# A change to a kernel

A Trainium2 kernel in raw Bass. Each change is traced through the code before it is run; then its result is given, and at the end why.

## The inputs

From the reference program:

~~~python
D_MODEL = 1024
BATCH = 1
SEQ = 4096
DEPTH = 1
CHUNK = 64
D_MIX = D_MODEL
SB_HEADS = 8
SB_HEAD_DIM = 64
SB_WIDTH = SB_HEADS * SB_HEAD_DIM
LRU_WIDTH = D_MIX - SB_WIDTH
LRU_BLOCKS = 8
LRU_BLOCK_W = LRU_WIDTH // LRU_BLOCKS
CONV_W = 4
RG_C = 8.0
Q_BLOCK = 128
N_GROUPS = 4
EXPERTS_PER_GROUP = 8
N_EXPERTS = N_GROUPS * EXPERTS_PER_GROUP
TOP_K_FINE = 2
D_EXPERT = 512
EPS = 1e-6
IN_COLS = 3 * SB_WIDTH + 2 * LRU_WIDTH
kernel_name = "hymba_stickbreak_rglru_hiermoe"
_drawn_inputs = setup_inputs
def setup_inputs(seed: int = 0) -> dict:
    key = jax.random.key(seed)
    ks = jax.random.split(key, 24)
    f32 = jnp.float32
    nrm = lambda k, shp, fan: jax.random.normal(k, shp, f32) * (fan ** -0.5)
    u_dec = jax.random.uniform(ks[10], (LRU_WIDTH,), f32, 0.9, 0.999)
    a0 = u_dec ** (1.0 / RG_C)
    lam = jnp.log(a0) - jnp.log1p(-a0)
    return {
        "x": jax.random.normal(ks[0], (BATCH, SEQ, D_MODEL), f32),
        "norm1_g": 1.0 + 0.05 * jax.random.normal(ks[1], (D_MODEL,), f32),
        "w_in": nrm(ks[2], (D_MODEL, IN_COLS), D_MODEL),
        "conv_w": nrm(ks[3], (CONV_W, LRU_WIDTH), CONV_W),
        "conv_b": 0.02 * jax.random.normal(ks[4], (LRU_WIDTH,), f32),
        "w_rgate": nrm(ks[5], (LRU_BLOCKS, LRU_BLOCK_W, LRU_BLOCK_W), LRU_BLOCK_W),
        "b_rgate": 0.02 * jax.random.normal(ks[6], (LRU_WIDTH,), f32),
        "w_igate": nrm(ks[7], (LRU_BLOCKS, LRU_BLOCK_W, LRU_BLOCK_W), LRU_BLOCK_W),
        "b_igate": 0.02 * jax.random.normal(ks[8], (LRU_WIDTH,), f32),
        "lam": lam,
        "sb_norm_g": 1.0 + 0.05 * jax.random.normal(ks[9], (SB_WIDTH,), f32),
        "lru_norm_g": 1.0 + 0.05 * jax.random.normal(ks[11], (LRU_WIDTH,), f32),
        "w_out": nrm(ks[12], (D_MIX, D_MODEL), D_MIX),
        "norm2_g": 1.0 + 0.05 * jax.random.normal(ks[13], (D_MODEL,), f32),
        "w_group": nrm(ks[14], (D_MODEL, N_GROUPS), D_MODEL),
        "b_group": 0.01 * jax.random.normal(ks[15], (N_GROUPS,), f32),
        "w_fine": nrm(ks[16], (D_MODEL, N_EXPERTS), D_MODEL),
        "b_fine": 0.01 * jax.random.normal(ks[17], (N_EXPERTS,), f32),
        "w_e_gate": nrm(ks[18], (N_EXPERTS, D_MODEL, D_EXPERT), D_MODEL),
        "w_e_up": nrm(ks[19], (N_EXPERTS, D_MODEL, D_EXPERT), D_MODEL),
        "w_e_down": nrm(ks[20], (N_EXPERTS, D_EXPERT, D_MODEL), D_EXPERT),
        "final_g": 1.0 + 0.05 * jax.random.normal(ks[21], (D_MODEL,), f32),
    }
def setup_inputs(seed=0):
    import zlib
    import numpy as np
    out = dict(_drawn_inputs(seed))
    spreads = {}
    factors = {'b_rgate': 6.326, 'b_igate': 5.089, 'b_group': 58.7, 'b_fine': 5.428}
    for name, (base, spread) in spreads.items():
        noise = np.random.default_rng([zlib.crc32(name.encode()), seed]).standard_normal(out[name].shape)
        drawn = base * np.exp(spread * noise) if base else spread * noise
        out[name] = __import__('jax').numpy.asarray(drawn.astype(out[name].dtype))
    for name, factor in factors.items():
        out[name] = (out[name] * factor).astype(out[name].dtype)
    return out
~~~

## The kernel

This version passes the check below. Parts that the changes do not touch are left out, as marked.

~~~python
from contextlib import ExitStack
import numpy as np
import concourse.bass as bass
from concourse import mybir
F32 = mybir.dt.float32
F32R = mybir.dt.float32r
BF16 = mybir.dt.bfloat16
I32 = mybir.dt.int32
U32 = mybir.dt.uint32
ALU = mybir.AluOpType
ACT = mybir.ActivationFunctionType
AX = mybir.AxisListType
P = 128
D = 1024
S = 4096
DC = D // P
GT = 512
NG = S // GT
TT = GT // P
NT = S // P
HD = 64
# ... lines 22 to 29 left out
NGRP = 4
EPG = 8
NE = NGRP * EPG
DE = 512
FC = DE // P
TOPK = 2
MAX_TILES = S * TOPK // P + NE
WIDE = MAX_TILES + 2
MATRICES = 3
WM = D * DE // P
LEAD = 2
PIECES = 4
MASKED = -1e30
VALID, LATER = S, 2 * S
# ... lines 44 to 46 left out
    def sem(name):
        held.append(nc.alloc_semaphore(name))
        return held[-1]
# ... lines 50 to 54 left out
    sb = lambda name, shape, dt=F32, align=32: ctx.enter_context(nc.sbuf_tensor(name, shape, dt, align_bytes=align))
    ps = lambda name, shape, dt=F32: ctx.enter_context(nc.psum_tensor(name, shape, dt))
    return sb, ps, sem
def hold(engine, k, semaphore, value):
    engine.wait_ge(semaphore, value)
    engine.sem_inc(k.passed, 1)
# ... lines 61 to 64 left out
        self.nc, self.k, self.io = nc, k, io
# ... lines 66 to 81 left out
        with self.nc.allow_non_contiguous_dma(reason="4 KB, once"):
            sp.dma_start(self.k.g_norm1[:], self.io.norm1_g.rearrange("(c p) -> p c", p=P)).then_inc(self.gain_loaded, 16)
    def load_others(self, sp):
        k, io = self.k, self.io
        with self.nc.allow_non_contiguous_dma(reason="parameters of a few KB, once"):
# ... lines 87 to 95 left out
        self.nc, self.k, self.io = nc, k, io
# ... lines 97 to 103 left out
        self.tr = [ps(f"{tag}tr{i}", [P, 2, TT, HD]) for i in range(2)]
# ... lines 105 to 137 left out
    def transpose(self, pe, G, c):
        for cc in (c, c + 1):
            for t in range(TT):
                for half in range(2):
                    lanes = slice(half * HD, (half + 1) * HD)
                    last = self.nc.tensor.transpose(self.tr[half][:, cc % 2, t, :],
                                                    self.x[lanes, t, cc * P:(cc + 1) * P], self.k.ident[lanes, lanes])
        last.then_inc(self.transposed, 2)
    def half_of(self, rows, n):
        return rows[:, n // 2 * 2:n // 2 * 2 + 2, :].rearrange("p c (t half q) -> p half c t q", half=2, q=HD)[:, n % 2]
    def high(self, act, G, steps=range(DC)):
        for n in steps:
            act.wait_ge(self.transposed, G * DC + n // 2 * 2 + 2)
            self.nc.scalar.activation(self.half_of(self.hi, n), self.tr[n % 2][:], ACT.Copy).then_inc(self.hi_ready, 1)
    def low(self, dve, G, steps=range(DC)):
# ... lines 153 to 177 left out
    def __init__(self, nc, src, cols, raw, sem, tag, depth=2):
# ... lines 179 to 184 left out
    def __init__(self, nc, src, cols, sb, sem, tag, gain=None, ahead=None):
# ... lines 186 to 192 left out
    def load(self, sp, chunks=range(DC)):
# ... lines 194 to 199 left out
    def high(self, act, chunks=range(DC)):
        for c in chunks:
            act.wait_ge(self.arrived[c % self.depth], 16 * (c // self.depth + 1))
            self.nc.scalar.activation(self.hi[:, c, :], self.raw[:, c % self.depth, :], ACT.Copy,
                                      scale=self.factor(c)).then_inc(self.high_ready, 1)
# ... lines 205 to 221 left out
        self.nc, self.io, self.hi, self.lo, self.early, self.banks = nc, io, hi, lo, early, banks
# ... lines 223 to 250 left out
    def product(self, pe, odd, bank, weights, col, chunks, first=0, last=DC - 1):
# ... lines 252 to 267 left out
        sb, ps, sem = alloc(nc, outer)
        weights = SplitWeights(nc, io.w_in[:, 0:3 * W_SB], 3 * W_SB, sb, sem, "qkv_", gain=k.g_norm1)
# ... lines 270 to 474 left out
        sb, ps, sem = alloc(nc, outer)
        weights = SplitWeights(nc, io.w_in[:, 3 * W_SB:], 2 * W_LRU, sb, sem, "lru_", gain=k.g_norm1, ahead=ahead)
# ... lines 477 to 705 left out
                def link(instruction):
                    count[0] += 1
                    instruction.then_inc(step, 1)
                    dve.wait_ge(step, count[0])
# ... lines 710 to 762 left out
    rows = {0: NG - 1, NG - 1: 0}.get(G, G) if isinstance(G, int) else G
# ... lines 764 to 766 left out
def attention(nc, k, io, next_weights):
    units = [(G, c) for G in range(NG - 1, -1, -1) for c in range(G, -1, -1)]
    U = len(units)
    K = 4 * U
    SCORE_LEAD, TURN_LEAD = 8, 2
    scale = HD ** -0.5
    with ExitStack() as ctx:
        sb, ps, sem = alloc(nc, ctx)
# ... lines 775 to 778 left out
        later = sb("att_later", [P, GT])
        R = sb("att_R", [P, 3, TT, 2, GT + 2])
# ... lines 781 to 799 left out
        block = ctx.enter_context(nc.Block())
# ... lines 801 to 994 left out
        def _(dve):
            dve.sem_inc(stay_ready, 2)
            dve.sem_inc(scanned, 8)
            dve.sem_inc(av_done, 4)
            dve.sem_inc(out_copied, 2)
            for h in range(2):
                dve.sem_inc(rt_done[h], 12)
            dve.sem_inc(rt_copied, 1)
            nc.vector.memset(stay[:, :, :, GT:GT + 2], 1.0).then_inc(ones_set, 1)
# ... lines 1004 to 1009 stand in the diff
        weights = SplitWeights(nc, io.w_out, D, sb, sem, "mix_", gain=k.g_mix, ahead=raw_weights)
        with ExitStack() as ctx:
            sb, ps, sem = alloc(nc, ctx)
            RING = 4
            NR = NGRP + NE
# ... lines 1015 to 1024 left out
            h = sb("mix_h", [P, RING, D])
# ... lines 1026 to 1032 stand in the diff
            SELECT_STEPS = 21
            iota_made, select_step = sem("mix_iota_made"), sem("mix_select_step")
            rms, rinv = sb("mix_rms", [P, 2]), sb("mix_rinv", [P, 2])
            sum2, rms2, rinv2 = sb("mix_sum2", [P, 1]), sb("mix_rms2", [P, 1]), sb("mix_rinv2", [P, 1])
            half_out = [[ps(f"mix_out{half}{n}", [P, GT]) for n in range(2)] for half in range(2)]
# ... lines 1038 to 1043 stand in the diff
            hi_ready = sem("mix_hi_ready")
# ... lines 1045 to 1085 left out
            def _(sp):
# ... lines 1087 to 1092 left out
                sp.dma_start(g_norm2[:], io.norm2_g.unsqueeze(0).partition_broadcast(P)).then_inc(params, 16)
                with nc.allow_non_contiguous_dma(reason="router weights, once"):
                    sp.dma_start(w_router[:, :, 0:NGRP], io.w_group.rearrange("(c p) n -> p c n", p=P)).then_inc(params, 16)
# ... lines 1096 to 1101 stand in the diff
                sp_group(sp, NG - 2, False, False)
# ... lines 1103 to 1105 left out
            def select(dve, G):
                count = [0]
                V = nc.vector
                def link(instruction):
                    count[0] += 1
                    instruction.then_inc(select_step, 1)
                    dve.wait_ge(select_step, G * SELECT_STEPS + count[0] + 1)
# ... lines 1113 to 1116 left out
                g_dist = k.g_dist[:, bass.ds(G * TT * NGRP, TT * NGRP)].rearrange("p (t n) -> p t n", n=NGRP)
# ... lines 1118 to 1122 left out
                link(V.tensor_reduce(s_first[:], s_cand[:], AX.X, ALU.min))
                link(V.tensor_tensor(s_pen[:], s_cand[:], spread(s_first[:], NGRP), ALU.is_equal))
                link(V.tensor_scalar(s_pen[:], s_pen[:], -MASKED, MASKED, ALU.mult, ALU.add))
# ... lines 1126 to 1142 stand in the diff
                for t in range(RING):
# ... lines 1144 to 1147 left out
                    nc.gpsimd.tensor_tensor(sq2[:, t % 2, :, :], pairs[:, :, 0, :], pairs[:, :, 1, :], ALU.add).then_inc(sq2_ready, 1)
# ... lines 1149 to 1157 stand in the diff
                    for half in range(2):
                        lanes = slice(half * HD, (half + 1) * HD)
# ... lines 1160 to 1191 left out
            def pe_group(pe, G, first, last):
                for t in range(RING):
# ... lines 1194 to 1199 left out
                    for half in range(2):
                        for n in range(2):
                            pe.wait_ge((half_ready, h_ready)[half], T * 2 + n + 1)
                            for c in range(half * NP, half * NP + NP):
                                for m, (a, w) in enumerate(((hi, weights.hi), (lo, weights.hi), (hi, weights.lo))):
# ... lines 1205 to 1210 stand in the diff
                                                           stop=(c == half * NP + NP - 1 and m == 2))
                            end.then_inc((first_done, second_done)[half], 1)
                        if half == 0:
                            pe_transposes(pe, T - 1, (t - 1) % RING)
# ... lines 1215 to 1220 stand in the diff
                hold(pe, k, u2_ready, NT + 1)
                hold(pe, k, u2_t_ready, NT)
# ... lines 1223 to 1278 left out
            def dve_group(dve, G, first, last):
                for t in range(RING):
# ... lines 1281 to 1296 left out
                    for n in range(2):
                        cols = slice(n * GT, (n + 1) * GT)
                        dve.wait_ge(second_done, T * 2 + n + 1 + 2 * RING)
                        dve.wait_ge(half_ready, T * 2 + n + 3)
                        nc.vector.scalar_tensor_tensor(h[:, t, cols], half_out[1][n][:], rinv[:, 1:2], h[:, t, cols],
# ... lines 1302 to 1307 stand in the diff
                    dve.wait_ge(rinv2_ready, T + 2)
                    if first and t == 0:
                        dve.wait_ge(params, 48)
                    nc.vector.scalar_tensor_tensor(u2[:, t, :], h[:, t, :], rinv2[:], g_norm2[:],
# ... lines 1312 to 1317 stand in the diff
                                 (half_ready, 2), (h_ready, 2), (squared, 1), (rms2_ready, 1), (rinv2_ready, 1),
                                 (u2_ready, 1), (u2_t_ready, 1), (logits_done, 2), (logits_ready, 1)):
                    dve.sem_inc(s, start)
                dve.wait_ge(iota_made, 1)
                nc.vector.tensor_copy(k.iota[:], iota_i[:]).then_inc(select_step, 1)
# ... lines 1323 to 1328 left out
class ExpertWeights:
# ... lines 1330 to 1347 left out
    def high(self, act, m, e):
        act.wait_ge(self.loaded[m], e * 16 + 16)
        for i in range(PIECES):
            cols = slice(i * WM // PIECES, (i + 1) * WM // PIECES)
            self.nc.scalar.activation(self.hi[:, m, cols], self.raw[:, m, cols], ACT.Copy).then_inc(self.high_ready[m], 1)
    def low(self, engine, m, e, pieces=range(PIECES)):
        for i in pieces:
            cols = slice(i * WM // PIECES, (i + 1) * WM // PIECES)
            engine.wait_ge(self.high_ready[m], e * PIECES + i + 1)
            engine.tensor_tensor(self.lo[:, m, cols], self.raw[:, m, cols], f32(self.hi[:, m, cols]),
                                 ALU.subtract).then_inc(self.low_ready[m], 1)
    def passes(self, a_hi, a_lo, m, chunks, col):
        row = WM // self.chunks[m]
        for a, w in ((a_hi, self.hi), (a_lo, self.hi), (a_hi, self.lo)):
            for c in chunks:
                yield a, a[:, c, :], w[:, m, c * row + col:c * row + col + GT]
# ... lines 1364 to 1455 stand in the diff
            def link(instruction):
                count[0] += 1
                instruction.then_inc(step, 1)
                dve.wait_ge(step, count[0])
# ... lines 1460 to 1473 stand in the diff
            dve.wait_ge(ratio_ready, 1)
            link(V.tensor_scalar(denom[:], ratio[:], 1.0, None, ALU.add))
# ... lines 1476 to 1539 stand in the diff
        xg = sb("ex_xg", [P, D])
# ... lines 1541 to 1545 left out
        gate, up = ps("ex_gate", [P, DE]), ps("ex_up", [P, DE])
        h_tr = [ps(f"ex_h_tr{i}", [P, GT])[:, 0:2 * P] for i in range(2)]
        x_tr = [ps(f"ex_x_tr{i}", [P, GT]) for i in range(2)]
        down = [ps(f"ex_down{i}", [P, GT]) for i in range(2)]
# ... lines 1550 to 1563 left out
        h_gathered, h_scattered, out_scattered = k.h_gathered, k.h_scattered, k.out_scattered
        params = sem("ex_params")
        squared, rms_ready, rinv_ready, out_ready = (sem("ex_" + n) for n in ("squared", "rms_ready", "rinv_ready", "out_ready"))
        block = ctx.enter_context(nc.Block())
# ... lines 1568 to 1580 left out
        def _(pool):
            def x_index(T):
                nc.gpsimd.tensor_copy(index["x"][:], k.ids[:, 0, bass.ds(T, 1)]).then_inc(index_ready, 1)
            def gather_x():
                pool.indirect_dma_start(out=xg[:], out_offset=None, in_=io.u2,
                                        in_offset=bass.IndirectOffsetOnAxis(ap=index["x"][:], axis=0)).then_inc(gathered, 16)
            def h_index(T):
                nc.gpsimd.tensor_copy(index["h"][:], k.ids[:, 0, bass.ds(T, 1)]).then_inc(h_index_ready, 1)
# ... lines 1589 to 1594 stand in the diff
                hold(pool, k, index_ready, T + 1)
# ... lines 1596 to 1604 left out
                nc.gpsimd.tensor_copy(index["later"][:], k.ids[:, 2, bass.ds(T, 1)]).then_inc(out_free, 1)
# ... lines 1606 to 1608 left out
                nc.gpsimd.tensor_copy(index["first"][:], k.ids[:, 1, bass.ds(T, 1)]).then_inc(first_index_ready, 1)
# ... lines 1610 to 1612 left out
            def scatter_later(T):
                hold(pool, k, out_free, T + 2)
                hold(pool, k, out_ready, T + 3)
                pool.indirect_dma_start(out=io.out, out_offset=bass.IndirectOffsetOnAxis(ap=index["later"][:], axis=0),
                                        in_=out[:], in_offset=None, bounds_check=S - 1, oob_is_err=False).then_inc(out_scattered, 16)
            def middle(T):
# ... lines 1619 to 1624 stand in the diff
            pool.wait_ge(index_ready, 1)
            gather_x()
            h_index(0)
            pool.wait_ge(h_index_ready, 1)
# ... lines 1629 to 1640 stand in the diff
            scatter_first(T + 1)
# ... lines 1642 to 1644 left out
        def transpose_x(pe):
            for c in range(DC):
                for half in range(2):
                    lanes = slice(half * HD, (half + 1) * HD)
# ... lines 1649 to 1742 left out
        def square_results(act, T):
# ... lines 1744 to 1747 left out
            nc.scalar.activation(junk[:], y[:], ACT.Square, accum_out=total[:]).then_inc(squared, 1)
            act.wait_ge(squared, T + 1)
            act.wait_ge(rinv_ready, T)
            nc.scalar.activation(rms[:], total[:], ACT.Sqrt, scale=1.0 / D, bias=k.eps[:]).then_inc(rms_ready, 1)
# ... lines 1752 to 1757 stand in the diff
                weights.high(act, 0, e + 1)
# ... lines 1759 to 1788 left out
        def multiply(dve, T):
            dve.wait_ge(silu_ready, T + 1)
            dve.wait_ge(up_done, T + 1)
# ... lines 1792 to 1802 stand in the diff
            dve.wait_ge(out_ready, T)
# ... lines 1804 to 1806 left out
            nc.vector.scalar_tensor_tensor(out[:], y[:], rinv[:], g_final[:], ALU.mult, ALU.mult).then_inc(out_ready, 1)
# ... lines 1808 to 1853 left out
def routed_experts(nc, k, io):
    with ExitStack() as ctx:
        sb, ps, sem = alloc(nc, ctx)
        k.weights = ExpertWeights(nc, k, io, sb, sem)
        route(nc, k, io)
        experts(nc, k, io)
class Names:
    pass
def build(nc, io):
    scratch = lambda name, shape, dt=F32: nc.dram_tensor("s_" + name, shape, dt, kind="Internal").ap()
    io.q_hi, io.q_lo = scratch("q_hi", [W_SB, S]), scratch("q_lo", [W_SB, S])
    io.k_hi, io.k_lo = scratch("k_hi", [W_SB, S]), scratch("k_lo", [W_SB, S])
    io.dv = scratch("dv", [S, W_SB])
    io.u_hi, io.u_lo = scratch("u_hi", [D, S]), scratch("u_lo", [D, S])
# ... lines 1868 to 1878 stand in the diff
        k.ident, k.ident_r = sb("ident", [P, P]), sb("ident_r", [P, P], F32R)
        k.rest, k.ones_bf, k.ones = sb("rest", [P, P], BF16), sb("ones_bf", [P, P], BF16), sb("ones", [P, 1])
# ... lines 1881 to 1891 left out
        with ExitStack() as first:
# ... lines 1893 to 1896 left out
            with ExitStack() as front:
# ... lines 1898 to 1902 left out
                groups = StoredGroups(nc, io, ug.hi, ug.lo, early, ug.tr, sem_front)
# ... lines 1904 to 1906 left out
        k.logits = sb("logits", [P, TT * (NGRP + NE)])
# ... lines 1908 to 1917 stand in the diff
# ... lines 1918 to 1924 left out
    io, arrays = Names(), {}
# ... lines 1926 to 1932 left out
        io.__dict__[name] = ap
    io.out = nc.dram_tensor("out", (batch * S, D), F32, kind="ExternalOutput").ap()
# ... lines 1935 to 1937 left out
~~~

## The check

Each version is built for the chip and then run in the instruction-level simulator with its race detector on. The run must end, and the outputs must be finite and agree with the reference within bounds. A version can fail by a data race, a semaphore race, a deadlock, NaN or inf, wrong values, a read of memory that it has not written, or a refusal by the build. The simulator fills memory that was never written with NaN and refuses most reads of bytes that still belong to an earlier tile. The race detector takes semaphore waits and drains, with what follows from them, as order. Queue order serves between TensorE's matmuls and transposes, except in the row-tile case below; on another engine it does not order a compute instruction's write after an earlier compute instruction's read, whatever the distance. It also counts as data races, when nothing orders them, two engines on one PSUM bank and 32-partition quadrant, reads included; two matmuls from different row tiles of one tiling mode into one bank and quadrant; and two Pool instructions in which different Q7 cores both read or both write the same 16 partitions, the cores being counted from each operand's start partition. A wait on an engine's compute instruction covers its earlier compute instructions. Most reads of SBUF or PSUM bytes last written under another tensor's name are refused, padding included.

## Change 1, to the kernel above

~~~diff
--- before.py
+++ after.py
@@ -1004,6 +1004,44 @@
             dve.wait_ge(later_ready, 2)
             dve.wait_ge(ones_set, 1)
             over_heads(dve, dve_pair)
+RANK_STEPS = 9
+def group_prefix(pe, nc, k, prefix):
+    both = k.both[:].rearrange("p (t e) -> p t e", e=NE)
+    out = prefix.rearrange("p (t e) -> p t e", e=NE)
+    nc.tensor.matmul(out, k.rest[:], both, start=True, stop=False)
+    nc.tensor.matmul(out, k.ones_bf[:], k.run[:].unsqueeze(1).to_broadcast([P, TT, NE]), start=False, stop=False)
+    for t in range(TT):
+        last = nc.tensor.matmul(out[:, t:, :], k.ones_bf[:], both[:, t:t + 1, :].to_broadcast([P, TT - t, NE]),
+                                start=False, stop=(t == TT - 1))
+    return last
+def group_ranks(dve, nc, k, prefix, G, prefix_done, done):
+    count = [0]
+    V = nc.vector
+    def link(instruction):
+        count[0] += 1
+        instruction.then_inc(k.rank_step, 1)
+        dve.wait_ge(k.rank_step, G * RANK_STEPS + count[0])
+    tokens = bass.ds(G * TT, TT)
+    first = k.first[:, :, tokens]
+    link(V.tensor_tensor(k.later[:], first[:, 0, :], first[:, 1, :], ALU.is_gt))
+    dve.wait_ge(k.scattered, G + 1)
+    for c, sign in enumerate((LATER, -LATER)):
+        link(V.scalar_tensor_tensor(k.code[:, c, :], k.later[:], float(sign), k.token_code[:, c, tokens], ALU.mult, ALU.add))
+    dve.wait_ge(prefix_done, done)
+    flat = lambda ap: ap.rearrange("p c t e -> p c (t e)")
+    link(V.tensor_tensor(flat(k.picked[:]), flat(k.hot[:]), prefix.unsqueeze(1).to_broadcast([P, TOPK, TT * NE]), ALU.mult))
+    link(V.tensor_reduce(k.rank[:], k.picked[:], AX.X, ALU.add))
+    link(V.scalar_tensor_tensor(k.rank[:], first, float(S), k.rank[:], ALU.mult, ALU.add))
+    link(V.tensor_scalar(k.place[:], k.rank[:], float(2 * NE * S), None, ALU.add))
+    dve.sem_inc(k.ranked, 1)
+    with nc.allow_low_precision(reason="whole numbers up to 128"):
+        link(V.tensor_reduce(k.added[:], k.both[:].rearrange("p (t e) -> p e t", e=NE), AX.X, ALU.add))
+    link(V.tensor_tensor(k.run[:], k.run[:], k.added[:], ALU.add))
+def scatter_codes(pool, k, io):
+    for c in range(TOPK):
+        for t in range(TT):
+            pool.indirect_dma_start(out=io.table, out_offset=bass.IndirectOffsetOnAxis(ap=k.place[:, c, t:t + 1], axis=0),
+                                    in_=k.code[:, c, t:t + 1], in_offset=None).then_inc(k.table_scattered, 16)
 def mix(nc, k, io, raw_weights):
     with ExitStack() as outer:
         sb, ps, sem = alloc(nc, outer)
@@ -1026,7 +1064,8 @@
             u2 = nc.alloc_sbuf_tensor_at("mix_u2", [P, RING, D], F32, offset=MIX_TOP - 8 * D * 4)
             u2_t = sb("mix_u2_t", [P, 2, DC, P])
             iota_i = sb("mix_iota_i", [P, P], I32)
-            s_fine, s_eq, s_hot = (sb("mix_s_" + n, [P, TT, NE]) for n in ("fine", "eq", "hot"))
+            s_fine, s_eq = (sb("mix_s_" + n, [P, TT, NE]) for n in ("fine", "eq"))
+            token_i = sb("mix_token_i", [P, NT], I32)
             s_cand, s_pen = (sb("mix_s_" + n, [P, TT, NGRP]) for n in ("cand", "pen"))
             s_max, s_first = (sb("mix_s_" + n, [P, TT]) for n in ("max", "first"))
             s_top = [sb(f"mix_s_top{i}", [P, TT]) for i in range(TOPK)]
@@ -1038,6 +1077,8 @@
             sums = ps("mix_sums", [P, 2])
             tr = [ps(f"mix_tr{i}", [P, GT]) for i in range(2)]
             logits = ps("mix_logits", [P, NR])
+            prefix = tr[0][:, 0:TT * NE]
+            tokens_made, cleared, prefix_done = sem("mix_tokens_made"), sem("mix_cleared"), sem("mix_prefix_done")
             params = sem("mix_params")
             raw_loaded = k.mix_raw_loaded
             x_loaded = [sem(f"mix_x_loaded{i}") for i in range(RING)]
@@ -1096,6 +1137,9 @@
                     sp.dma_start(w_router[:, :, NGRP:], io.w_fine.rearrange("(c p) n -> p c n", p=P)).then_inc(params, 16)
                 for t in range(2, RING):
                     load(sp, 0, t)
+                sp.wait_ge(cleared, 1)
+                sp.dma_start(io.table.rearrange("(p a n) one -> p a (n one)", p=P, n=P),
+                             k.g_dist[:].unsqueeze(1).to_broadcast([P, NE * S // (P * P), P])).then_inc(k.table_cleared, 16)
                 sp_group(sp, 0, True, False)
                 with sp.Fori(1, NG - 2) as G:
                     sp_group(sp, G, False, False)
@@ -1126,17 +1170,16 @@
                 link(V.tensor_tensor(grouped(s_fine[:]), grouped(logit[:, :, NGRP:]),
                                      s_pen[:].unsqueeze(3).to_broadcast([P, TT, NGRP, EPG]), ALU.add))
                 for c in range(TOPK):
-                    found = s_hot if c == 0 else s_eq
+                    found = k.hot[:, c, :, :]
                     first = k.first[:, c, bass.ds(G * TT, TT)]
                     link(V.tensor_reduce(s_top[c][:], s_fine[:], AX.X, ALU.max))
                     link(V.tensor_tensor(s_eq[:], s_fine[:], spread(s_top[c][:], NE), ALU.is_equal))
                     link(V.scalar_tensor_tensor(s_eq[:], s_eq[:], -2.0 * NE, along(NE), ALU.mult, ALU.add))
                     link(V.tensor_reduce(first, s_eq[:], AX.X, ALU.min))
-                    link(V.tensor_tensor(found[:], s_eq[:], spread(first, NE), ALU.is_equal))
+                    link(V.tensor_tensor(found, s_eq[:], spread(first, NE), ALU.is_equal))
                     if c == 0:
-                        link(V.scalar_tensor_tensor(s_fine[:], s_hot[:], 3 * MASKED, s_fine[:], ALU.mult, ALU.add))
-                link(V.tensor_tensor(k.both[:, bass.ds(G * TT * NE, TT * NE)].rearrange("p (t e) -> p t e", e=NE),
-                                     s_hot[:], s_eq[:], ALU.add))
+                        link(V.scalar_tensor_tensor(s_fine[:], found, 3 * MASKED, s_fine[:], ALU.mult, ALU.add))
+                link(V.tensor_tensor(k.both[:].rearrange("p (t e) -> p t e", e=NE), k.hot[:, 0, :, :], k.hot[:, 1, :, :], ALU.add))
                 link(V.tensor_tensor(k.dist[:, bass.ds(G * TT, TT)], s_top[1][:], s_top[0][:], ALU.subtract))
                 assert count[0] == SELECT_STEPS
             def pool_group(pool, G, first, last):
@@ -1149,9 +1192,20 @@
                     pool.wait_ge(sq2_ready, T + 3)
                     halves = sq2[:, t % 2, :, :].rearrange("p (h two) s -> p h two s", two=2)
                     nc.gpsimd.tensor_tensor(sq4[:, t % 2, :, :], halves[:, :, 0, :], halves[:, :, 1, :], ALU.add).then_inc(sq4_ready, 1)
+                    if t == 2 and not first:
+                        hold(pool, k, k.ranked, G)
+                        scatter_codes(pool, k, io)
+                    if t == 3 and not first:
+                        hold(pool, k, k.table_scattered, G * (16 * TOPK * TT))
+                        pool.sem_inc(k.scattered, 1)
             @block.gpsimd
             def _(pool):
                 nc.gpsimd.iota(iota_i[:], pattern=[[1, P]], base=0, channel_multiplier=0).then_inc(iota_made, 1)
+                nc.gpsimd.memset(k.g_dist[:], 0.0).then_inc(cleared, 1)
+                for block, rows in ((slice(0, TT), NG - 1), (slice(TT, NT - TT), 1), (slice(NT - TT, NT), 0)):
+                    nc.gpsimd.iota(token_i[:, block], pattern=[[P, block.stop - block.start]], base=rows * GT,
+                                   channel_multiplier=1).then_inc(tokens_made, 1)
+                nc.gpsimd.memset(k.run[:], 0.0).then_inc(tokens_made, 1)
                 groups(pool, pool_group)
             def pe_transposes(pe, T, t):
                 for c in range(DC):
@@ -1205,6 +1259,8 @@
                                     if (half, n, c, m) == (0, 1, NP - 1, 2):
                                         pe.wait_ge(u2_ready, T + 1)
                                         pe.wait_ge(u2_t_ready, T)
+                                        if t == 2 and not first:
+                                            pe.wait_ge(k.rank_step, G * RANK_STEPS)
                                     end = nc.tensor.matmul(half_out[half][n][:], a[:, t, c, :],
                                                            w[:, c, n * GT:(n + 1) * GT],
                                                            start=(c == half * NP and m == 0),
@@ -1215,6 +1271,9 @@
                     if first and t == 1:
                         pe.wait_ge(params, 48)
                     pe_logits(pe, T - 1, (t - 1) % RING)
+                    if t == 1 and not first:
+                        pe.wait_ge(select_step, G * SELECT_STEPS + 1)
+                        group_prefix(pe, nc, k, prefix).then_inc(prefix_done, 1)
             @block.tensor
             def _(pe):
                 groups(pe, pe_group)
@@ -1302,6 +1361,8 @@
                                                        ALU.mult, ALU.add).then_inc(h_ready, 1)
                     if not (first and t == 0):
                         dve_logits(dve, T - 1, (t - 1) % RING)
+                    if t == 1 and not first:
+                        group_ranks(dve, nc, k, prefix, G - 1, prefix_done, G)
                     dve.wait_ge(rms2_ready, T + 2)
                     dve.wait_ge(u2_ready, T + 1)
                     nc.vector.reciprocal(rinv2[:], rms2[:]).then_inc(rinv2_ready, 1)
@@ -1312,6 +1373,14 @@
                                                    ALU.mult, ALU.mult).then_inc(u2_ready, 1)
                     if t == 0 and not first:
                         select(dve, G - 1)
+                    if t == 3 and first:
+                        dve.wait_ge(tokens_made, 4)
+                        for c in range(TOPK):
+                            nc.vector.tensor_scalar(k.token_code[:, c, :], token_i[:], float(VALID + c * LATER), None,
+                                                    ALU.add).then_inc(tokens_made, 1)
+                        dve.wait_ge(tokens_made, 4 + TOPK)
+                        dve.wait_ge(k.table_cleared, 16)
+                        dve.sem_inc(k.scattered, 1)
             @block.vector
             def _(dve):
                 for s, start in ((sums_done, 2), (sq2_ready, 2), (rms_ready, 1), (rinv_ready, 1), (second_done, 2 * RING),
@@ -1364,92 +1433,66 @@
 def route(nc, k, io):
     with ExitStack() as ctx:
         sb, ps, sem = alloc(nc, ctx)
-        NR = NGRP + NE
-        token_i, token_f = sb("rt_token_i", [P, NT], I32), sb("rt_token_f", [P, NT])
         small = lambda name, *shape: sb("rt_" + name, [P, NT, *shape])
         g_exp, g_sum, g_prob = small("g_exp", NGRP), small("g_sum"), small("g_prob")
-        lane_room = sb("rt_lane_room", [P, TOPK, NT * NE])
-        hots = sb("rt_hots", [P, TOPK, NT * NE])
-        hot = [hots[:, i, :].rearrange("p (t e) -> p t e", e=NE) for i in range(TOPK)]
-        slot_all, picked = small("slot_all", NE), small("picked", NE)
         ratio, denom, share = small("ratio"), small("denom"), small("share")
-        seg = sb("rt_seg", [P, NE, NT])
-        sums = sb("rt_sums", [P, 2, NE * NT])
-        upto = sums[:, 1, :].rearrange("p (e t) -> p e t", t=NT)
-        base = sb("rt_base", [P, NE, NT])
-        count_f, tiles_f, end_f, start_f, ones_e = (sb("rt_" + n, [P, NE]) for n in ("count_f", "tiles_f", "end_f", "start_f", "ones_e"))
-        count_i = sb("rt_count_i", [P, NE], I32)
-        tiles_i = sb("rt_tiles_i", [P, NE], I32)
-        slot_f = sb("rt_slot_f", [P, TOPK, NT])
-        slot_i, lane_i, row_i = (sb("rt_" + n, [P, TOPK, NT], I32) for n in ("slot_i", "lane_i", "row_i"))
-        lane_f, row_f = (sb("rt_" + n, [P, TOPK, NT]) for n in ("lane_f", "row_f"))
-        BT = 8
-        lane_hot = lane_room[:].rearrange("p b (t n) -> p b t n", t=BT)
-        row_facts = [room[:].rearrange("p b n -> p (b n)")[:, 0:BT * 2 * WIDE].rearrange("p (t f n) -> p t f n", t=BT, f=2)
-                     for room in (hots, sums)]
-        later, token_code = small("later"), sb("rt_token_code", [P, TOPK, NT])
-        weight = sb("rt_weight", [P, TOPK, NT])
-        code_i = sb("rt_code_i", [P, WIDE], I32)
-        prefix = [ps(f"rt_prefix{i}", [P, GT]) for i in range(2)]
-        total = ps("rt_total", [P, 2 * GT])
-        place = ps("rt_place", [P, 2 * WIDE])
+        weight, later = sb("rt_weight", [P, TOPK, NT]), sb("rt_later", [P, 2, NT])
+        part = sb("rt_part", [P, TOPK, NT])
+        by_code = sb("rt_by_code", [P, 4, NT])
+        count_f, tiles_f, end_f, ones_e = (sb("rt_" + n, [P, NE]) for n in ("count_f", "tiles_f", "end_f", "ones_e"))
+        count_i, tiles_i = sb("rt_count_i", [P, NE], I32), sb("rt_tiles_i", [P, NE], I32)
+        lane_i, lane = sb("rt_lane_i", [P, 1], I32), sb("rt_lane", [P, 1])
+        met, tile_facts, begun = sb("rt_met", [P, 3, NE]), sb("rt_tile_facts", [P, 2]), sb("rt_begun", [P, 1])
+        row_f, row_i = sb("rt_row_f", [P, 1]), sb("rt_row_i", [P, 1], I32)
+        codes, code_i = sb("rt_codes", [P, P]), sb("rt_code_i", [P, WIDE], I32)
+        word = sb("rt_word", [P, 2, WIDE], I32)
+        prefix = ps("rt_prefix", [P, TT * NE])
+        total = ps("rt_total", [P, NE])
+        turned = ps("rt_turned", [P, P])
         tables = ps("rt_tables", [1, 2 * P])
-        met, tile_facts = sb("rt_met", [P, 2, NE]), sb("rt_tile_facts", [P, 2])
-        facts_ready, tables_done = sem("rt_facts_ready"), sem("rt_tables_done")
-        placed, hot_ready, coded = sem("rt_placed"), sem("rt_hot_ready"), sem("rt_coded")
+        prefix_done, counted = sem("rt_prefix_done"), sem("rt_counted")
+        facts_ready, tables_done, row_ready = sem("rt_facts_ready"), sem("rt_tables_done"), sem("rt_row_ready")
+        codes_loaded, codes_turned = sem("rt_codes_loaded"), sem("rt_codes_turned")
         iota_ready, step, g_exp_ready, ratio_ready = sem("rt_iota_ready"), sem("rt_step"), sem("rt_g_exp_ready"), sem("rt_ratio_ready")
-        counted = sem("rt_counted")
+        by_code_ready = sem("rt_by_code_ready")
         weights = k.weights
         block = ctx.enter_context(nc.Block())
-        def spread(ap, n):
-            return ap.unsqueeze(2).to_broadcast([P, NT, n])
-        def along(n):
-            return k.iota[:, 0:n].unsqueeze(1).to_broadcast([P, NT, n])
         @block.gpsimd
         def _(pool):
-            for block, rows in ((slice(0, TT), NG - 1), (slice(TT, NT - TT), 1), (slice(NT - TT, NT), 0)):
-                nc.gpsimd.iota(token_i[:, block], pattern=[[P, block.stop - block.start]], base=rows * GT, channel_multiplier=1)
-            nc.gpsimd.memset(ones_e[:], 1.0)
-            nc.gpsimd.memset(seg[:], 1.0).then_inc(iota_ready, 1)
-            pool.wait_ge(iota_ready, 1)
-            nc.gpsimd.memset(seg[:, :, 0:1], 0.0).then_inc(iota_ready, 1)
+            nc.gpsimd.iota(lane_i[:], pattern=[[0, 1]], base=0, channel_multiplier=1).then_inc(iota_ready, 1)
+            nc.gpsimd.memset(ones_e[:], 1.0).then_inc(iota_ready, 1)
+            nc.gpsimd.memset(by_code[:], 0.0).then_inc(iota_ready, 1)
+            pool.wait_ge(k.ranked, NG)
+            scatter_codes(pool, k, io)
+            pool.wait_ge(row_ready, 1)
+            pool.wait_ge(k.table_scattered, 16 * TOPK * NT)
+            pool.indirect_dma_start(out=codes[:], out_offset=None, in_=io.table.rearrange("(r n) one -> r (n one)", n=P),
+                                    in_offset=bass.IndirectOffsetOnAxis(ap=row_i[:], axis=0)).then_inc(codes_loaded, 16)
         @block.sync
         def _(sp):
             weights.load(sp, 0)
+            sp.wait_ge(by_code_ready, 1)
+            to = io.weight_table.rearrange("(p f t) one -> p f (t one)", p=P, t=NT)
+            for block, rows in ((slice(0, TT), NT - TT), (slice(TT, NT - TT), TT), (slice(NT - TT, NT), 0)):
+                sp.dma_start(to[:, :, rows:rows + block.stop - block.start], by_code[:, :, block]).then_inc(k.weights_stored, 16)
         @block.scalar
         def _(act):
             nc.scalar.activation(g_exp[:].rearrange("p t n -> p (t n)"), k.g_dist[:], ACT.Exp).then_inc(g_exp_ready, 1)
             nc.scalar.activation(ratio[:], k.dist[:], ACT.Exp).then_inc(ratio_ready, 1)
             weights.high(act, 0, 0)
-            for turn in range(TOPK * NT // BT):
-                c, t = divmod(turn * BT, NT)
-                act.wait_ge(coded, turn + 1)
-                for i in range(BT):
-                    row = row_facts[turn % 2][:, i, 1, :]
-                    nc.scalar.activation(row, row, ACT.Copy, scale=weight[:, c, t + i:t + i + 1]).then_inc(hot_ready, 1)
-            for m in range(1, MATRICES):
-                weights.high(act, m, 0)
         @block.tensor
         def _(pe):
-            by_expert = k.both[:].rearrange("p (t e) -> p e t", e=NE)
-            for i in range(2):
-                last = nc.tensor.matmul(total[:, i * GT:(i + 1) * GT], k.ones_bf[:], by_expert[:, i * NE // 2:(i + 1) * NE // 2, :],
-                                        start=True, stop=True)
+            group_prefix(pe, nc, k, prefix[:]).then_inc(prefix_done, 1)
+            nc.tensor.matmul(total[:], k.ones_bf[:], k.run[:], start=True, stop=False)
+            for t in range(TT):
+                last = nc.tensor.matmul(total[:], k.ones_bf[:], k.both[:, t * NE:(t + 1) * NE], start=False, stop=(t == TT - 1))
             last.then_inc(counted, 1)
-            for i in range(2):
-                last = nc.tensor.matmul(prefix[i][:], k.rest[:], k.both[:, i * GT:(i + 1) * GT], start=True, stop=True)
-            last.then_inc(counted, 1)
-            for turn in range(TOPK * NT // BT):
-                for t in range(BT):
-                    pe.wait_ge(hot_ready, turn * BT + t + 1)
-                    last = nc.tensor.matmul(place[:], lane_hot[:, turn % 2, t, :],
-                                            row_facts[turn % 2][:, t, :, :].rearrange("p f n -> p (f n)"),
-                                            start=(turn == 0 and t == 0), stop=(turn == TOPK * NT // BT - 1 and t == BT - 1))
-                last.then_inc(placed, 1)
             pe.wait_ge(facts_ready, 1)
             for i in range(2):
                 last = nc.tensor.matmul(tables[0:1, i * P:(i + 1) * P], tile_facts[:, i:i + 1], k.ident[:], start=True, stop=True)
             last.then_inc(tables_done, 1)
+            pe.wait_ge(codes_loaded, 16)
+            nc.tensor.transpose(turned[:], codes[:], k.ident[:]).then_inc(codes_turned, 1)
         @block.vector
         def _(dve):
             count = [0]
@@ -1460,14 +1503,31 @@
             def done(sem_ready):
                 dve.sem_inc(sem_ready, 1)
             V = nc.vector
-            dve.wait_ge(iota_ready, 2)
-            link(V.tensor_copy(token_f[:], token_i[:]))
-            for c in range(TOPK):
-                link(V.scalar_tensor_tensor(hot[c], along(NE), -2.0 * NE, spread(k.first[:, c, :], NE), ALU.add, ALU.is_equal))
-            link(V.tensor_tensor(later[:], k.first[:, 0, :], k.first[:, 1, :], ALU.is_gt))
-            for c, (sign, base_code) in enumerate(((LATER, VALID), (-LATER, VALID + LATER))):
-                link(V.scalar_tensor_tensor(token_code[:, c, :], later[:], float(sign), token_f[:], ALU.mult, ALU.add))
-                link(V.tensor_scalar(token_code[:, c, :], token_code[:, c, :], float(base_code), None, ALU.add))
+            dve.wait_ge(counted, 1)
+            group_ranks(dve, nc, k, prefix[:], NG - 1, prefix_done, 1)
+            dve.wait_ge(iota_ready, 3)
+            link(V.tensor_copy(lane[:], lane_i[:]))
+            link(V.tensor_scalar(count_f[:], total[:], float(P - 1), None, ALU.add))
+            link(V.tensor_copy(count_i[:], count_f[:]))
+            link(V.tensor_scalar(tiles_i[:], count_i[:], 7, None, ALU.logical_shift_right))
+            link(V.tensor_copy(tiles_f[:], tiles_i[:]))
+            link(V.tensor_scalar(tiles_f[:], tiles_f[:], 1.0, None, ALU.max))
+            link(V.tensor_tensor_scan(end_f[:], ones_e[:], tiles_f[:], 0.0, ALU.mult, ALU.add))
+            link(V.tensor_scalar(met[:, 0, :], end_f[:], lane[:], None, ALU.is_le))
+            link(V.tensor_scalar(met[:, 1, :], end_f[:], -1.0, lane[:], ALU.add, ALU.is_le))
+            link(V.tensor_tensor(met[:, 2, :], met[:, 0, :], tiles_f[:], ALU.mult))
+            link(V.tensor_reduce(tile_facts[:], met[:, 0:2, :], AX.X, ALU.add))
+            link(V.tensor_reduce(begun[:], met[:, 2, :], AX.X, ALU.add))
+            link(V.tensor_scalar(tile_facts[:], tile_facts[:], float(NE - 1), None, ALU.min))
+            link(V.scalar_tensor_tensor(row_f[:], tile_facts[:, 0:1], float(S // P), lane[:], ALU.mult, ALU.add))
+            link(V.tensor_tensor(row_f[:], row_f[:], begun[:], ALU.subtract))
+            link(V.tensor_scalar(row_i[:], row_f[:], float(NE * S // P - 1), None, ALU.min))
+            done(row_ready)
+            link(V.tensor_tensor(tile_facts[:, 1:2], tile_facts[:, 1:2], tile_facts[:, 0:1], ALU.subtract))
+            done(facts_ready)
+            link(V.tensor_copy(k.tile_count[0:1, 0:1], end_f[0:1, NE - 1:NE]))
+            link(V.tensor_scalar(end_f[0:1, 0:1], end_f[0:1, NE - 1:NE], -2.0, None, ALU.add))
+            link(V.tensor_copy(k.tile_count[0:1, 1:2], end_f[0:1, 0:1]))
             dve.wait_ge(g_exp_ready, 1)
             link(V.tensor_reduce(g_sum[:], g_exp[:], AX.X, ALU.add))
             link(V.reciprocal(g_prob[:], g_sum[:]))
@@ -1476,64 +1536,29 @@
             link(V.reciprocal(share[:], denom[:]))
             link(V.tensor_tensor(weight[:, 0, :], share[:], g_prob[:], ALU.mult))
             link(V.tensor_tensor(weight[:, 1, :], weight[:, 0, :], ratio[:], ALU.mult))
-            dve.wait_ge(counted, 1)
-            link(V.tensor_tensor_scan(sums[:, 1, :], seg[:].rearrange("p e t -> p (e t)"), total[:], 0.0, ALU.mult, ALU.add))
-            link(V.tensor_scalar(count_f[:], upto[:, :, NT - 1], float(P - 1), None, ALU.add))
-            link(V.tensor_copy(count_i[:], count_f[:]))
-            link(V.tensor_scalar(tiles_i[:], count_i[:], 7, None, ALU.logical_shift_right))
-            link(V.tensor_copy(tiles_f[:], tiles_i[:]))
-            link(V.tensor_scalar(tiles_f[:], tiles_f[:], 1.0, None, ALU.max))
-            link(V.tensor_tensor_scan(end_f[:], ones_e[:], tiles_f[:], 0.0, ALU.mult, ALU.add))
-            link(V.tensor_tensor(start_f[:], end_f[:], tiles_f[:], ALU.subtract))
-            link(V.scalar_tensor_tensor(base[:], start_f[:].unsqueeze(2).to_broadcast([P, NE, NT]), float(P), upto, ALU.mult, ALU.add))
-            dve.wait_ge(counted, 2)
-            for i in range(2):
-                half = NT // 2
-                link(V.tensor_tensor(slot_all[:, i * half:(i + 1) * half, :], prefix[i][:].rearrange("p (t e) -> p t e", e=NE),
-                                     base[:, :, i * half:(i + 1) * half].rearrange("p e t -> p t e"), ALU.add))
-            for c in range(TOPK):
-                link(V.tensor_tensor(picked[:], slot_all[:], hot[c], ALU.mult))
-                link(V.tensor_reduce(slot_f[:, c, :], picked[:], AX.X, ALU.add))
-            link(V.tensor_copy(slot_i[:], slot_f[:]))
-            link(V.tensor_scalar(lane_i[:], slot_i[:], P - 1, None, ALU.bitwise_and))
-            link(V.tensor_scalar(row_i[:], slot_i[:], 7, None, ALU.logical_shift_right))
-            link(V.tensor_copy(lane_f[:], lane_i[:]))
-            link(V.tensor_copy(row_f[:], row_i[:]))
-            for turn in range(TOPK * NT // BT):
-                c, t = divmod(turn * BT, NT)
-                if turn >= 2:
-                    dve.wait_ge(placed, turn - 1)
-                lanes, rows = lane_hot[:, turn % 2, :, :], row_facts[turn % 2]
-                wide = lambda ap, n: ap.unsqueeze(2).to_broadcast([P, BT, n])
-                numbers = lambda n: k.iota[:, 0:n].unsqueeze(1).to_broadcast([P, BT, n])
-                link(V.tensor_tensor(lanes, wide(lane_f[:, c, t:t + BT], P), numbers(P), ALU.is_equal))
-                link(V.tensor_tensor(rows[:, :, 1, :], wide(row_f[:, c, t:t + BT], WIDE), numbers(WIDE), ALU.is_equal))
-                link(V.tensor_tensor(rows[:, :, 0, :], rows[:, :, 1, :], wide(token_code[:, c, t:t + BT], WIDE), ALU.mult))
-                done(coded)
-            lane = token_f[:, NT - TT:NT - TT + 1]
-            link(V.tensor_scalar(met[:, 0, :], end_f[:], lane, None, ALU.is_le))
-            link(V.tensor_scalar(met[:, 1, :], end_f[:], -1.0, lane, ALU.add, ALU.is_le))
-            link(V.tensor_reduce(tile_facts[:], met[:], AX.X, ALU.add))
-            link(V.tensor_scalar(tile_facts[:], tile_facts[:], float(NE - 1), None, ALU.min))
-            link(V.tensor_tensor(tile_facts[:, 1:2], tile_facts[:, 1:2], tile_facts[:, 0:1], ALU.subtract))
-            done(facts_ready)
-            link(V.tensor_copy(k.tile_count[0:1, 0:1], end_f[0:1, NE - 1:NE]))
-            link(V.tensor_scalar(end_f[0:1, 0:1], end_f[0:1, NE - 1:NE], -2.0, None, ALU.add))
-            link(V.tensor_copy(k.tile_count[0:1, 1:2], end_f[0:1, 0:1]))
+            link(V.tensor_tensor(later[:, 0, :], k.first[:, 0, :], k.first[:, 1, :], ALU.is_gt))
+            link(V.tensor_tensor(later[:, 1, :], k.first[:, 0, :], k.first[:, 1, :], ALU.is_lt))
+            for flag in range(2):
+                link(V.tensor_tensor(part[:], weight[:], later[:, ::-1, :] if flag == 0 else later[:], ALU.mult))
+                link(V.tensor_tensor(by_code[:, 2 * flag + 1, :], part[:, 0, :], part[:, 1, :], ALU.add))
+            done(by_code_ready)
             dve.wait_ge(tables_done, 1)
             for i, table in enumerate((k.tile_expert, k.tile_last)):
                 link(V.tensor_copy(table[:], tables[0:1, i * P:i * P + WIDE]))
-            dve.wait_ge(placed, TOPK * NT // BT)
-            link(V.tensor_copy(code_i[:], place[:, 0:WIDE]))
+            dve.wait_ge(codes_turned, 1)
+            link(V.tensor_copy(code_i[:], turned[:, 0:WIDE]))
             link(V.tensor_scalar(k.ids[:, 0, :], code_i[:], VALID - 1, None, ALU.bitwise_and))
             link(V.tensor_scalar(k.ids[:, 1, :], code_i[:], VALID, None, ALU.bitwise_xor))
             link(V.tensor_scalar(k.ids[:, 2, :], code_i[:], VALID + LATER, None, ALU.bitwise_xor))
-            link(V.tensor_copy(k.slot_weight[:], place[:, WIDE:2 * WIDE]))
+            link(V.tensor_scalar(word[:, 0, :], code_i[:], P - 1, None, ALU.bitwise_and))
+            link(V.tensor_scalar(word[:, 1, :], code_i[:], 7, None, ALU.logical_shift_right))
+            link(V.scalar_tensor_tensor(k.ids[:, 3, :], word[:, 0, :], float(P), word[:, 1, :], ALU.mult, ALU.add))
 def experts(nc, k, io):
     with ExitStack() as ctx:
         sb, ps, sem = alloc(nc, ctx)
         weights = k.weights
-        index = {use: sb(f"ex_index_{use}", [P, 1], I32) for use in ("x", "h", "first", "later")}
+        index = {use: sb(f"ex_index_{use}", [P, 1], I32) for use in ("x", "h", "first", "later", "weight")}
+        slot_weight, weight_index_ready = sb("ex_slot_weight", [P, 1]), sem("ex_weight_index_ready")
         acc, out, junk = sb("ex_acc", [P, D]), sb("ex_out", [P, D]), sb("ex_junk", [P, D])
         g_final = sb("ex_g_final", [P, D])
         total, rms, rinv = sb("ex_total", [P, 1]), sb("ex_rms", [P, 1]), sb("ex_rinv", [P, 1])
@@ -1589,6 +1614,12 @@
             def gather_h():
                 pool.indirect_dma_start(out=acc[:], out_offset=None, in_=io.h,
                                         in_offset=bass.IndirectOffsetOnAxis(ap=index["h"][:], axis=0)).then_inc(h_gathered, 16)
+            def gather_weight(T):
+                nc.gpsimd.tensor_copy(index["weight"][:], k.ids[:, 3, bass.ds(T, 1)]).then_inc(weight_index_ready, 1)
+                hold(pool, k, weight_index_ready, T + 1)
+                pool.indirect_dma_start(out=slot_weight[:], out_offset=None, in_=io.weight_table,
+                                        in_offset=bass.IndirectOffsetOnAxis(ap=index["weight"][:], axis=0)
+                                        ).then_inc(k.weight_gathered, 16)
             def next_x(T):
                 hold(pool, k, x_transposed[1], T)
                 x_index(T)
@@ -1619,6 +1650,7 @@
                 next_x(T + 3)
                 free_out(T)
                 scatter_first(T)
+                gather_weight(T + 1)
                 next_h(T + 1)
                 scatter_later(T)
             x_index(0)
@@ -1629,12 +1661,15 @@
             gather_h()
             next_x(1)
             next_x(2)
+            pool.wait_ge(k.weights_stored, 48)
+            gather_weight(0)
             middle(0)
             with pool.Fori(1, pool.value_load(k.tile_count[0:1, 1:2], min_val=NE - 2, max_val=MAX_TILES - 2)) as T:
                 middle(T)
             T = pool.value_load(k.tile_count[0:1, 1:2], min_val=NE - 2, max_val=MAX_TILES - 2)
             free_out(T)
             scatter_first(T)
+            gather_weight(T + 1)
             next_h(T + 1)
             scatter_later(T)
             free_out(T + 1)
@@ -1752,6 +1787,8 @@
         @block.scalar
         def _(act):
             x_high(act, 0)
+            for m in range(1, MATRICES):
+                weights.high(act, m, 0)
             e, last = expert(act, 0), last_tile(act, 0)
             with act.If_eq(last, 1):
                 act.wait_ge(gate_done, 1)
@@ -1792,11 +1829,12 @@
             nc.vector.tensor_tensor(hidden[:], silu[:], up[:], ALU.mult).then_inc(hidden_ready, 1)
         def add_results(dve, T):
             dve.wait_ge(h_gathered, T * 16)
+            dve.wait_ge(k.weight_gathered, T * 16)
             dve.wait_ge(out_ready, T + 1)
             for n in range(2):
                 cols = slice(n * GT, (n + 1) * GT)
                 dve.wait_ge(down_done[n], T + 1)
-                nc.vector.scalar_tensor_tensor(y[:, cols], down[n][:], k.slot_weight[:, bass.ds(T - 1, 1)], acc[:, cols],
+                nc.vector.scalar_tensor_tensor(y[:, cols], down[n][:], slot_weight[:], acc[:, cols],
                                                ALU.mult, ALU.add).then_inc(y_ready[n], 1)
         def normalize_results(dve, T):
             dve.wait_ge(rms_ready, T + 1)
@@ -1868,11 +1906,17 @@
     io.mix_t = scratch("mix_t", [D, S])
     io.h = scratch("h", [S, D])
     io.u2 = scratch("u2", [S, D])
+    io.table = scratch("table", [NE * S, 1])
+    io.weight_table = scratch("weight_table", [P * P, 1])
     with ExitStack() as ctx:
         sb, ps, sem = alloc(nc, ctx)
         k = Names()
         k.passed = sem("passed")
         k.x_gathered = sem("x_gathered")
+        k.table_cleared, k.table_scattered = sem("table_cleared"), sem("table_scattered")
+        k.scattered = sem("scattered")
+        k.rank_step, k.ranked = sem("rank_step"), sem("ranked")
+        k.weights_stored, k.weight_gathered = sem("weights_stored"), sem("weight_gathered")
         k.h_gathered = sem("h_gathered")
         k.h_scattered = sem("h_scattered")
         k.out_scattered = sem("out_scattered")
@@ -1908,10 +1952,15 @@
         k.iota = sb("iota", [P, P])
         k.g_dist, k.dist = sb("g_dist", [P, NT * NGRP]), sb("dist", [P, NT])
         k.first = sb("first", [P, TOPK, NT])
-        k.both = sb("both", [P, NT * NE], BF16)
-        k.slot_weight = sb("slot_weight", [P, WIDE])
+        k.hot = sb("hot", [P, TOPK, TT, NE])
+        k.picked = sb("picked", [P, TOPK, TT, NE])
+        k.both = sb("both", [P, TT * NE], BF16)
+        k.added, k.run = sb("added", [P, NE], BF16), sb("run", [P, NE], BF16)
+        k.token_code = sb("token_code", [P, TOPK, NT])
+        k.later, k.rank = sb("later", [P, TT]), sb("rank", [P, TOPK, TT])
+        k.code, k.place = sb("code", [P, TOPK, TT]), sb("place", [P, TOPK, TT], I32)
         k.tile_expert, k.tile_last = sb("tile_expert", [1, WIDE], I32), sb("tile_last", [1, WIDE], I32)
-        k.ids = sb("ids", [P, 3, WIDE], I32)
+        k.ids = sb("ids", [P, 4, WIDE], I32)
         k.tile_count = sb("tile_count", [1, 2], I32)
         mix(nc, k, io, out_weights)
         routed_experts(nc, k, io)
~~~

### Trace

1. Hunks in order.
- `group_prefix`, `group_ranks` and `scatter_codes` are new. They touch `k.both`, `k.run`, `k.hot`, `k.rank`, `k.code`, `k.place`, `io.table`, `k.rank_step`, `k.ranked`, `k.scattered` and `k.table_scattered`.
- `mix`: `token_i` is added, `s_hot` goes, and `prefix` is a view of `tr[0]`. SP clears `io.table` from `k.g_dist`. Select writes `k.hot`. Pool scatters at t=2 and counts at t=3. PE makes the prefix at t=1. DVE ranks at t=1 and builds `token_code` at t=3 of group 0.
- `route`: placement matmuls are replaced by a row gather and a transpose, and `by_code` is stored to `io.weight_table`. ACT's `weights.high` for m=1,2 moves to `experts`.
- `experts`: `slot_weight` becomes [P,1], gathered per tile.
- `build`: two DRAM tables, semaphores and small buffers are added.

2. Ranks. The old code added an inclusive total to `k.rest @ both`, so `rest` subtracts the tokens from this one onward. The new loop adds tile t to `out[:, t:, :]`, also inclusive, plus `run`. `run` holds at most 32 per lane and expert, exact in BF16. `first` is e-64, so `first*S + rank + 2*NE*S` is e*4096+rank, below 2^24. The first matmul has start=True over all 128 columns, and the later ones accumulate onto set bits. Values close.

3. Step counts. `group_ranks` links 1 + 2 + 4 + 2 = 9, equal to RANK_STEPS. Select replaces links one for one, so 21 stands. PE in group G waits `select_step` for G*21+1; select(G-1) ends at (G-1)*21+21+1, the same. `prefix_done` reaches G in group G, as passed. In `route`, G=7 starts at 63, which the seven earlier calls left.

4. Does PE overwrite `tr[0]` under DVE's read? The next transposes come after the wait for `rank_step >= G*RANK_STEPS`, reached only at DVE's last link. Before the prefix, `pe_logits` has consumed `u2_t`, copied from `tr`; its wait is left out. DVE changes `run` only after `prefix_done`, and in `route` also after `counted`. Closed on the printed side.

5. Scatter loop. DVE's own increment makes `scattered` 1, and Pool adds one in each of groups 1 to 7, giving 8. The waits are G+1: 1 at the first call, 4 at G=3, 8 in `route`. Eight DMAs give 128 per group, matching `G * (16 * TOPK * TT)`; the final wait is 1024. `ranked` is G at Pool's t=2, and DVE's t=1 needs nothing from Pool's t=2. No cycle shows.

6. Clear. `k.g_dist` is zeroed by Pool, then `cleared` releases SP. DVE waits `table_cleared` 16 at t=3 of group 0, before select writes `g_dist` in group 1. The view is 128 x 8 x 128 = 131072 elements, equal to NE*S. Scatters follow `ranked`, hence follow the clear. `tokens_made` goes 4 then 6, with DVE waiting for each.

7. Tile rows. `begun` sums the tiles of finished experts, so row = expert*32 + lane - begun, clamped to 1023. Lanes beyond the last tile read expert 31's rows, finite values used at most for prefetch gathers. An expert with no tokens reads cleared codes: ids 0, 4096 and 12288, the last two skipped by `bounds_check` where that is printed. `turned[:, 0:WIDE]` fits, 98 of 128.

8. Weights. code & 127 is the lane; code >> 7 is t + 32 for valid + 64 for later. Index lane*128 + that matches "(p f t)" with f=4, t=32. `later[:, ::-1, :]` pairs each weight with its not-later flag. The three stores reorder blocks 28, 4 and 0 as `token_i` has them.

9. `slot_weight` reuse. `gather_weight(T+1)` follows `scatter_first(T)`, whose source wait is left out but which sends out tile T's result. DVE waits `weight_gathered` T*16 for tile T-1, and T gathers have then been issued. The index tile is rewritten only after that chain. The last gather is T+1 = count-1, as needed.

10. PSUM in `route`. DVE finishes `prefix` and `total` before `row_ready` and `facts_ready`. `tables` may be read while PE writes `turned`. Their bytes in order are 512, 128, 512, 1024, sum 2176, so they sit in different banks if a tensor may not straddle or is padded. The allocator's rule is not printed; no finding.

11. Who waits for the store of `by_code`? SP in `route` runs `sp.dma_start(to[...], by_code[:, :, block]).then_inc(k.weights_stored, 16)` three times and ends. The name is new, so every use is in the diff. The only wait is `pool.wait_ge(k.weights_stored, 48)` in `experts`, after `gather_h()`, `next_x(1)` and `next_x(2)`. Nothing in `route` waits for it.

12. Is the memory reused before that wait? `by_code` belongs to `route`'s ExitStack, freed before `experts` allocates. From the common base, `route` takes g_exp 512, g_sum 128, g_prob 128, ratio/denom/share 384, weight 256, later 256, part 256. `by_code` is then at 1920 to 2432. `experts` takes five index tiles at 32 bytes (160) and `slot_weight` (192), then `acc` at 192 to 4288. `acc` covers `by_code`.

13. `gather_h()` writes `acc` by DMA after `index_ready` and `h_index_ready` only, neither of which follows the store. The Trainium skill, under DMA: Bandwidth & Descriptors, says the ordering available is the completion semaphore, and that DMAs on shared engines are not otherwise ordered. A block's closing barrier holds engines, whereas these transfers run on the DMA engines after issue. So the store's reads of `by_code` and the gather's write of `acc` are unordered, a read against a later write of the same bytes. An alternative order through the codes chain fails too: `codes_loaded` tracks a different DMA.

14. Moved ACT work: `weights.high(act, 1..2, 0)` now follows `x_high(act, 0)`, which needs only x and its transposes. No cycle in the printed lines.

15. Weighing: arithmetic, counts and tile loops close. The unwaited store over freed memory is met on every schedule at the start of `experts`, unless the end of a block also waits for outstanding DMAs, which is not shown. The forecast is a data race between the `by_code` store and the first gather into `acc`.

Verdict before the run: it fails with a data race (chance of passing: 32 in 100).

### Result

The version failed with a data race.

~~~text
RaceCondition: Single-core race (core 0)
WRITE(ex_acc) without proper synchronization with prior op READ(rt_by_code) that updates weights_stored to 16, but this WRITE only waited on weights_stored >= 0. Both are SDMA packets (numbered per (queue, engine) ring, over the whole run, in the order their producers registered them): prior is packets on HWDGE queue of SP (qSPDynamicHW) engines 0,1,2,3,4,5,6,7,8,9,10,11,12,13,14,15 (#645 on engine 0); current is packets on SWDGE queue 0 (qPoolDynamic) engines 0,1,2,3,4,5,6,7,8,9,10,11,12,13,14,15 (#66 on engine 0): different DMA queues, and nothing but a waited semaphore orders packets across [cut]
Prior Instruction I-21905 :  SP DMACopy wait:S[rt_by_code_ready]>=1 out=[dt.float32@s_weight_table_set+28:[[32, 512], [1, 1], [1, 4]]] in=[dt.float32@rt_by_code_set:[[128, 128], [32, 4], [1, 4]]] queue=qSPDynamicHW mode=Copy oob_is_err=True cce_op=AluOpType.bypass single_packet=False ant_dge_precooked=False  update:S[weights_stored]+=16
Current Instruction I-22121 :  PL DMACopy out=[dt.float32@ex_acc_set:[[1024, 128], [1, 1024]]] in=[dt.float32@s_h_set:[[1024, 4096], [1, 1024]], dt.int32@ex_index_h_set:[[1, 128], [1, 1]], R[Pool_last_index_22119]] queue=qPoolDynamic mode=Copy oob_is_err=True cce_op=AluOpType.bypass single_packet=False ant_dge_precooked=False  update:S[h_gathered]+=16
~~~

## Trying a fix

Steps 11 to 13 found this fault. The message's prior READ(rt_by_code), on qSPDynamicHW, is the first store, taking `weights_stored` to 16; its WRITE(ex_acc), on qPoolDynamic, is `gather_h()`, having waited only for 0. The store must finish before `route` frees `by_code`, so SP has to wait there for 48.

~~~diff
--- before.py
+++ after.py
@@ -1476,4 +1476,5 @@
             for block, rows in ((slice(0, TT), NT - TT), (slice(TT, NT - TT), TT), (slice(NT - TT, NT), 0)):
                 sp.dma_start(to[:, :, rows:rows + block.stop - block.start], by_code[:, :, block]).then_inc(k.weights_stored, 16)
+            sp.wait_ge(k.weights_stored, 48)
         @block.scalar
         def _(act):
~~~

Three stores give 3 * 16 = 48, so SP leaves `route` only after every read of `by_code` has ended, and the closing barrier carries that to Pool's gather wherever `acc` lies. The stores need only `by_code_ready`, which DVE reaches without SP, so no cycle arises. No space changes, and Pool's own wait for 48 stays. The remaining risk is a fault in the tile loop or wrong values, not reached before; the recounted indices and waits there close. Chance of passing: 84 in 100.

The patched version passed the check.

The run confirms that 48 on SP before `route` closes ends the race and hides no second fault in the simulator; the version was not run on a chip. It cures the fault. The try's "so SP has to wait there for 48" is too strict: the rule asks only that the stores end before a conflicting write of those bytes, so Pool's wait for 48 placed ahead of `gather_h()` would also order this write. The patch as run gives up the overlap of the three stores with the start of `experts`, and Pool's wait for 48 now adds no order. The forecast's "the recounted indices and waits there close" leaned on left-out lines, among them the waits of `scatter_first`.

## Why change 1 failed

The deciding rule stands in the message and in the Trainium skill's DMA page: DMAs issued by SP are ordered before DMAs on another queue only by a waited completion semaphore. The failing run shows that the end of `route`'s block did not order the stores still in flight. Before the change nothing needed it here: no printed DMA in `route` read a buffer of its own stack, and the weights stayed on chip in `k.slot_weight`. On a chip a late store could send gathered `h` values out as weights.

The trace in hindsight. Steps 11 to 13 decided it. The result settles the doubt of step 15, "unless the end of a block also waits for outstanding DMAs": it does not cover these. Steps 4, 7 and 9 leaned partly on left-out lines. Step 13's "A block's closing barrier holds engines" spoke of unprinted behaviour, and the failure agrees with it. Step 10 left the PSUM layout open; the patched version keeps that layout and passes in the simulator.

To carry over. When a change issues a DMA on a scoped buffer and leaves its completion wait to a later scope, check what that scope places on the same bytes and whether any conflicting access to them is not ordered after the wait: any write if the DMA reads the buffer, any read or write if it writes it.
